# A change to a kernel

A Trainium2 kernel in raw Bass. Each change is traced through the code before it is run; then its result is given, and at the end why.

## The inputs

From the reference program:

~~~python
D_MODEL = 1024
BATCH = 1
SEQ = 512
DEPTH = 1
DEC_BATCH = 8
DEC_SEQ = 1
PAST_LEN = 1024
PAGE_SIZE = 128
MIX_WIDTH = D_MODEL
CONV_CH = MIX_WIDTH // 2
CONV_K = 31
HEAD_DIM = 64
N_HEADS = (MIX_WIDTH - CONV_CH) // HEAD_DIM
N_KV = 2
GQA_R = N_HEADS // N_KV
ROT_DIM = HEAD_DIM // 4
ROPE_THETA = 500000.0
CMP_LEN = 32
CMP_STRIDE = 16
CMP_HIDDEN = 2 * HEAD_DIM
SEL_BLOCK = 64
N_SEL = 16
WINDOW = 512
Q_BLOCK = 64
D_FF = 4 * D_MODEL
N_IN = 2 * CONV_CH + N_HEADS * HEAD_DIM + 6 * N_KV * HEAD_DIM + 3 * N_HEADS
EPS = 1e-6
NEG = -1e30
kernel_name = 'hymba_conformer_nsa_decode_step'
~~~

The reference program's inputs, by name, type and shape:

~~~text
x_prompt: float32 [1, 512, 1024]
x_sample: float32 [8, 1, 1024]
cache_k_cmp: float32 [1, 80, 128, 2, 64]
cache_v_cmp: float32 [1, 80, 128, 2, 64]
cache_k_sel: float32 [1, 80, 128, 2, 64]
cache_v_sel: float32 [1, 80, 128, 2, 64]
cache_k_win: float32 [1, 8, 512, 2, 64]
cache_v_win: float32 [1, 8, 512, 2, 64]
cache_conv: float32 [1, 8, 30, 512]
page_table: int32 [8, 8]
g_pre_mix: float32 [1, 1024]
w_in: float32 [1, 1024, 2328]
conv_w: float32 [1, 31, 512]
conv_b: float32 [1, 512]
conv_ln_g: float32 [1, 512]
conv_ln_b: float32 [1, 512]
cmp_k_w1: float32 [1, 32, 64, 128]
cmp_k_b1: float32 [1, 128]
cmp_k_w2: float32 [1, 128, 64]
cmp_k_pe: float32 [1, 32, 64]
cmp_v_w1: float32 [1, 32, 64, 128]
cmp_v_b1: float32 [1, 128]
cmp_v_w2: float32 [1, 128, 64]
cmp_v_pe: float32 [1, 32, 64]
w_out: float32 [1, 1024, 1024]
g_post_mix: float32 [1, 1024]
g_pre_ffn: float32 [1, 1024]
w_up: float32 [1, 1024, 4096]
w_down: float32 [1, 4096, 1024]
g_post_ffn: float32 [1, 1024]
~~~

## The kernel

This version passes the check below. Parts that the changes do not touch are left out, as marked.

~~~python
from contextlib import ExitStack
import numpy as np
import concourse.bass as bass
from concourse import mybir
F32 = mybir.dt.float32
F32R = mybir.dt.float32r
BF16 = mybir.dt.bfloat16
I32 = mybir.dt.int32
U32 = mybir.dt.uint32
ALU = mybir.AluOpType
ACT = mybir.ActivationFunctionType
AX = mybir.AxisListType
P = 128
D = 1024
KT = D // P
TP = 512
NS = 8
T = TP + NS
HT = T // 2
QT = TP // P
CH = 512
CT = CH // P
TAPS = 31
HD = 64
NH = 8
G = 2
# ... lines 27 to 31 left out
STRIDE = 16
NCH_S = PAST // STRIDE
NCH_P = TP // STRIDE
# ... lines 35 to 41 left out
V_GPRE, V_CB, V_LG, V_LB, V_GPOST, V_GPRE2, V_GPOST2 = 0, 8, 12, 16, 20, 28, 36
V_B1, V_CW, V_PE = 44, 46, 46 + CT * TAPS
N_VEC = V_PE + 32
C_ID, C_PERM, C_COS, C_SIN = 0, 128, 256, 256 + T
# ... lines 46 to 53 left out
C_J = C_OV + 16
C_CI = C_J + 14
C_PAR = C_CI + 2
N_C = C_PAR + 2
ROPE = (1, 0, 1, 0, 1, 0, 1, 1, 1, 1)
TOKSLOT = {0: 0, 1: 1, 2: 2, 4: 3}
# ... lines 60 to 65 left out
TV_SUM, TV_XC = 3, 4
TV_NRM = TV_XC + CT + 1
def hymba_step(nc, A):
    ctx = ExitStack()
    with ctx:
        def psum(name):
            return ctx.enter_context(nc.psum_tensor(name, [P, 2, 512], F32))
        def sem(name):
            return ctx.enter_context(nc.semaphore(name))
# ... lines 75 to 86 left out
        def sb(name, shape, dt=F32):
            return ctx.enter_context(nc.sbuf_tensor(name, shape, dt))
# ... lines 89 to 91 left out
        wL = [sb(f"wL{i}", [P, BW], F32R) for i in range(2)]
        vec = sb("vec", [P, N_VEC])
        ones = sb("ones", [P, 2, P])
# ... lines 95 to 100 stand in the diff
            [("cH", [P, CT, T], F32R), ("cL", [P, CT, T], F32R)],
            [("hcp", [P, 2, P], F32), ("ysm", [P, T], F32), ("ctmp", [P, CT, NS, TAPS], F32)],
# ... lines 103 to 107 left out
        cH, cL, hcp, ysm, ctmp = (a[n] for n in ("cH", "cL", "hcp", "ysm", "ctmp"))
        oH, oL, od = b["oH"], b["oL"], b["od"]
        rks, rkw = ([b[n][:, i, :] for i in range(2)] for n in ("rks", "rkw"))
        actH = [(cH if k < CT else oH)[:, k % CT, :] for k in range(KT)]
        actL = [(cL if k < CT else oL)[:, k % CT, :] for k in range(KT)]
# ... lines 113 to 123 left out
        ffn = [("hH", [P, 16, T], F32R), ("hL", [P, 16, T], F32R), ("fs", [P, KT, T], F32),
               ("r2", [P, T], F32), ("r4", [P, T], F32),
               ("rl0", [P, T], F32), ("rl1", [P, T], F32), ("h20", [P, T], F32), ("h21", [P, T], F32)]
        inproj = [("sg", [P, T], F32), ("zr0", [P, T], F32), ("zr1", [P, T], F32), ("zr2", [P, T], F32),
# ... lines 128 to 135 stand in the diff
                ("rawc0", [P, 2048], F32), ("rawc1", [P, 2048], F32),
                ("hc0", [P, XW], F32), ("hc1", [P, XW], F32)]
        attn = [("KTb0", [P, 1536], F32), ("KTb1", [P, 1536], F32), ("PT", [P, 832], F32), ("PTn", [8, 128], F32),
# ... lines 139 to 147 left out
        tail = [("mixT", [P, KT, T], F32)]
        out = {}
        with ExitStack() as pre:
            for name, shape, dt in base:
                out[name] = pre.enter_context(nc.sbuf_tensor(name, shape, dt))
            with ExitStack() as scope:
                for name, shape, dt in cmp_:
# ... lines 155 to 161 stand in the diff
        for name, shape, dt in ffn:
# ... lines 163 to 171 stand in the diff
        (KTb0, KTb1, PT, PTn, Ss, Sw, Pd, Sc0, pnT, im1, im2, sb0, tj, tg, gB, nw, dsm, Qc, Qpad,
         Pb0, Pb1, Pb2, PTb0, PTb1, Pc0, Pc1, PcT, smc, smx, sms, smr) = (out[n] for n, _, _ in attn)
# ... lines 174 to 177 left out
        def C(c0, n, p0=0, p1=P):
            return cst[p0:p1, c0 - C_PERM:c0 - C_PERM + n]
        PA, PB, PR, PS = psum("PA"), psum("PB"), psum("PR"), psum("PS")
        PZ = [PA, PB]
        s_vec, s_cst, s_x, s_misc, s_wg, s_pt, s_us = (sem(n) for n in (
            "vec_loaded", "const_loaded", "x_loaded", "w2_loaded", "wg_loaded", "pt_loaded", "us_loaded"))
        s_raw = [sem(f"block_loaded{i}") for i in range(2)]
        s_whi, s_split, s_wgs = sem("block_hi"), sem("block_split"), sem("wg_split")
        s_init, s_initd, s_idx = sem("pool_init"), sem("dve_init"), sem("idx_ready")
        s_grp = sem("group_done")
        s_gmm = sem("gates_done")
        s_sq, s_st, s_std, s_rinv = sem("squared"), sem("mean_fed"), sem("std_ready"), sem("rinv_ready")
        s_nt, s_nh, s_nl = sem("norm_tmp"), sem("norm_hi"), sem("norm_lo")
        s_sig, s_u, s_z = sem("sigmoid_ready"), sem("glu_ready"), sem("z_ready")
        s_rot, s_rot2, s_t1, s_rope = sem("rot_done"), sem("rot_used"), sem("cos_done"), sem("roped")
        s_tok, s_tokA, s_tokD, s_kzc = sem("tok_done"), sem("tok_evac_act"), sem("tok_evac_dve"), sem("kz_copied")
        s_gt, s_gtt, s_gtk = sem("gates_sig"), sem("gates_turned"), sem("gates_ready")
        s_out = sem("stores_done")
# ... lines 196 to 202 stand in the diff
        s_kt, s_ktA, s_ktD, s_sc = sem("k_turned"), sem("k_evac_act"), sem("k_evac_dve"), sem("scores_done")
        s_q = sem("q_padded")
        s_dA, s_dV, s_dP = sem("dec_act"), sem("dec_dve"), sem("dec_pe")
        s_dpv = sem("dec_pv")
        s_cS, s_cX, s_cP, s_cT, s_cE = (sem(n) for n in ("pc_scores", "pc_exp", "pc_probs", "pc_turned", "pc_evac"))
        s_cV = sem("pc_dve")
# ... lines 209 to 215 stand in the diff
        s_tv, s_ta, s_tp = sem("tail_dve"), sem("tail_act"), sem("tail_pe")
        s_evt = sem("tile_evacuated")
        s_scaled, s_res = sem("branch_scaled"), sem("residual_added")
        s_r = sem("mlp_scale_step")
        s_h2, s_hh, s_hl = sem("h_squared"), sem("h_hi"), sem("h_lo")
        s_fz = sem("fs_zeroed")
        s_y = sem("y_ready")
# ... lines 223 to 226 left out
        def _(sp):
            sp.dma_start(vec[:, :], A["vecs"]).then_inc(s_vec, 16)
# ... lines 229 to 236 stand in the diff
                sp.dma_start(wraw[slot][:, :], A_wblk[bass.ds(b, 1)].rearrange("o p n -> (o p) n"))\
                    .then_inc(s_raw[slot], 16)
            with sp.Fori(1, 6) as i:
                for s in range(2):
                    sp.wait_ge(s_split, 2 * i + s - 1)
                    load(s, 2 * i + s)
            sp.wait_ge(s_split, SPLITS(10))
            sp.dma_start(wraw[0][:, :], A_wblk[12]).then_inc(s_raw[0], 16)
            for b in (13, 14):
                sp.wait_ge(s_pcm, b - 12)
                sp.dma_start(wraw[b % 2][:, :], A_wblk[b]).then_inc(s_raw[b % 2], 16)
            with sp.Fori(0, (N_BLOCKS - 15) // 2) as i:
                for e in range(2):
                    sp.wait_ge(s_split, 12 + 2 * i + e)
                    load(1 - e, 15 + 2 * i + e)
            for k in range(KT):
                sp.wait_ge(s_y, k + 1)
                sp.dma_start(A["y_fm"][:, k, :], xT[:, k, :]).then_inc(s_out, 16)
            sp.wait_ge(s_out, 16 * (KT + 4))
            sp.wait_ge(s_tokst, 16 * 10)
            sp.wait_ge(s_kcd, 16 * 2)
# ... lines 258 to 269 stand in the diff
            pool.wait_ge(s_init, 6)
            def split(b, s, raw_count, n_split, free_sem=None, free_count=0):
                pool.wait_ge(s_raw[s], raw_count)
                if free_sem is not None:
                    pool.wait_ge(free_sem, free_count)
                pool.tensor_tensor(wH[s][:, :], wraw[s][:, :], zero[:, :].broadcast_to([P, BW]), ALU.add)\
                    .then_inc(s_whi, 1)
                pool.wait_ge(s_whi, n_split)
                pool.tensor_tensor(wL[s][:, :], wraw[s][:, :], wH[s][:, :].bitcast(F32), ALU.subtract)\
                    .then_inc(s_split, 1)
            pools_c = [A["pool_kc"], A["pool_vc"]]
            def gather(u):
                kv, pr = divmod(u, 4)
                if u >= 2:
                    pool.wait_ge(s_xt, 4 * (u - 1))
                pool.indirect_dma_start(rawc[u % 2][:, :], None, pools_c[kv],
                                        bass.IndirectOffsetOnAxis(ap=idx[:, pr:pr + 1], axis=0))\
# ... lines 287 to 294 stand in the diff
            gather(4)
            gather(5)
            gather(6)
            split(2, 0, 32, 3, s_cmm, 4)
            gather(7)
# ... lines 300 to 305 stand in the diff
                    split(2 * i + s, s, 16 * i + 16, 2 * i + s + 1, s_grp, 4 * i + 2 * s - 6)
            pool.wait_ge(s_wg, 16)
            pool.tensor_copy(wgH[:, :], wg[:, :]).then_inc(s_wgs, 1)
            pool.wait_ge(s_wgs, 1)
            pool.tensor_tensor(wgL[:, :], wg[:, :], wgH[:, :].bitcast(F32), ALU.subtract).then_inc(s_wgs, 1)
# ... lines 311 to 325 stand in the diff
                kv, b = divmod(i, NS)
                pool.indirect_dma_start(rks[i % 2][:, :], None, pools_s[kv],
# ... lines 328 to 343 left out
            for k in range(KT):
                pool.wait_ge(s_scaled, k + 1)
                pool.tensor_tensor(xT[:, k, :], xT[:, k, :], mixT[:, k, :], ALU.add).then_inc(s_res, 1)
# ... lines 347 to 350 left out
            for k in range(KT):
                pool.wait_ge(s_scaled, KT + k + 1)
                pool.tensor_tensor(xT[:, k, :], xT[:, k, :], fs[:, k, :], ALU.add).then_inc(s_y, 1)
        @block.scalar
        def _(act):
# ... lines 356 to 364 left out
            def root(norm):
                act.wait_ge(s_st, KT * (norm + 1))
                act.activation(rb[:, :].rearrange("p (a b) -> p a b", a=2), PS[:, :, 0:HT], ACT.Sqrt,
                               bias=epsc[:, :]).then_inc(s_std, 1)
            def x_evac(u, i):
                act.wait_ge(s_xt, 4 * u + i + 1)
                act.activation(XH[u % 2][:, 2 * i:2 * i + 2, 0:256],
                               PR[:, i % 2, :].rearrange("p (j n) -> p j n", j=2), ACT.Copy).then_inc(s_xh, 1)
            def gelu(u):
                kv = u // 4
                act.wait_ge(s_cmm, u + 1)
                act.wait_ge(s_bias, kv + 1)
                if u >= 2:
                    act.wait_ge(s_w2m, u - 1)
                act.activation(hc[u % 2][:, 0:256], PA[:, u % 2, 0:256], ACT.Gelu_apprx_tanh,
                               bias=biasc[:, kv:kv + 1]).then_inc(s_gelu, 1)
            act.wait_ge(s_vec, 32)
            for u in range(8):
# ... lines 383 to 385 left out
                if pr == 0:
                    act.wait_ge(s_pei, 2)
                    act.activation(XH[u % 2][:, :, 256:258], vec[:, V_PE + 16 * kv:V_PE + 16 * kv + 16]
                                   .rearrange("p (a j) -> p j a", a=2), ACT.Copy).then_inc(s_pe, 1)
                for i in range(4):
                    x_evac(u, i)
                if 2 <= u < 6:
                    act.wait_ge(s_x, 16)
                    for k in (2 * u - 4, 2 * u - 3):
                        if k >= 2:
                            act.wait_ge(s_st, k - 1)
                        act.activation(sq[k % 2][:, :], xT[:, k, :], ACT.Square).then_inc(s_sq, 1)
                if u == 6:
                    act.wait_ge(s_init, 6)
# ... lines 400 to 411 stand in the diff
                dst = vtok[:, (c - 3) // 2] if c in (3, 5) else ktok[:, TOKSLOT[c]]
                act.activation(dst[:, 0:QT, :], PS[:, 0, :].rearrange("p (t d) -> p t d", t=QT), ACT.Copy)\
                    .then_inc(s_tokA, 1)
            def store_tok(c):
                act.wait_ge(s_tokA, c + 1)
                act.wait_ge(s_tokD, c + 1)
                src = vtok[:, (c - 3) // 2] if c in (3, 5) else ktok[:, TOKSLOT[c]]
                act.dma_start(A["p_rows"][c].rearrange("(t p) d -> p t d", p=P), src[:, 0:QT, :])\
                    .then_inc(s_kcd if c < 2 else s_tokst, 16)
                dst = A["s_rows"][c] if c < 4 else A["s_win"][c - 4][:, WIN - 1, :]
                act.dma_start(dst, src[0:NS, QT, :]).then_inc(s_tokst, 16)
            def kz_copies(bi, kfi):
                act.wait_ge(s_rope, kfi + 1)
                for g in range(G):
# ... lines 426 to 432 stand in the diff
                        act.wait_ge(s_grp, n + 1)
                        if n >= 2:
# ... lines 435 to 437 left out
                else:
                    z = n - 8
                    act.wait_ge(s_grp, n + 1)
                    if z >= 3:
# ... lines 442 to 451 stand in the diff
                        kz_copies(1, 2)
# ... lines 453 to 459 left out
            act.dma_start(A["pconv"], uP[:, :, TP:TP + TAPS - 1]).then_inc(s_out, 16)
# ... lines 461 to 480 stand in the diff
                if b >= 2:
                    act.wait_ge(s_sc, b - 1)
                act.wait_ge(s_kt, 3 * b + 1)
# ... lines 484 to 504 stand in the diff
            act.wait_ge(s_dV, DV_CMAX)
            act.activation(Sc0[:, 0:63], PB[0:64, 1, 0:63], ACT.Exp, bias=dsm[:, 0:1], accum_out=dsm[:, 1:2])\
# ... lines 507 to 511 left out
            act.activation(Ss[:, 0:PAST + 1], Ss[:, 0:PAST + 1], ACT.Exp, bias=dsm[:, 8:9], accum_out=dsm[:, 9:10])\
# ... lines 513 to 518 stand in the diff
            for g in range(G):
                h = slice(g * HD, (g + 1) * HD)
                act.activation(oH[h, :, TP:T],
                               PS[h, 0, 0:64].rearrange("p (b g r) -> p g r b", b=NS, g=G)[:, g], ACT.Copy)\
                    .then_inc(s_dA, 1)
            for i in range(QT):
# ... lines 525 to 527 left out
                act.activation(PcT[:, :, i * P:(i + 1) * P],
                               PR[:, i % 2, 0:256].rearrange("p (a q) -> p a q", a=2), ACT.Copy).then_inc(s_cE, 1)
            for s in range(N_UNITS + 2):
                if s < N_UNITS:
# ... lines 532 to 535 left out
                    act.activation(Pb[s % 3][:, 0:(i + 1) * P], PZ[s // 2 % 2][:, s % 2, 0:(i + 1) * P], ACT.Exp,
                                   bias=smx[:, s:s + 1], accum_out=sms[:, s:s + 1]).then_inc(s_ex, 1)
# ... lines 538 to 580 left out
        def _(dve):
# ... lines 582 to 592 left out
            for i, X in enumerate((XH[0], XH[1], XL[0], XL[1])):
                ins = dve.memset(X[:, :, 256:XW].bitcast(U32), 0)
# ... lines 595 to 600 left out
            for u in range(8):
                kv, pr = divmod(u, 4)
                if pr == 0:
                    dve.wait_ge(s_pel, 2)
                    dve.wait_ge(s_pe, kv + 1)
                    dve.tensor_tensor(XL[u % 2][:, :, 256:258], vec[:, V_PE + 16 * kv:V_PE + 16 * kv + 16]
                                      .rearrange("p (a j) -> p j a", a=2), XH[u % 2][:, :, 256:258].bitcast(F32),
                                      ALU.subtract).then_inc(s_pec, 1)
                for i in range(4):
                    c = slice(2 * i, 2 * i + 2)
                    dve.wait_ge(s_xh, 4 * u + i + 1)
                    dve.tensor_tensor(XL[u % 2][:, c, 0:256], PR[:, i % 2, :].rearrange("p (j n) -> p j n", j=2),
                                      XH[u % 2][:, c, 0:256].bitcast(F32), ALU.subtract).then_inc(s_xl, 1)
                if pr == 1:
                    dve.wait_ge(s_cmm, u)
                    dve.tensor_tensor(biasc[:, kv:kv + 1], PA[:, (u - 1) % 2, 256:257],
                                      vec[:, V_B1 + kv:V_B1 + kv + 1], ALU.add).then_inc(s_bias, 1)
# ... lines 618 to 621 left out
                if u >= 6:
                    for k in range(4 * (u - 6), 4 * (u - 5)):
                        if k >= 2:
                            dve.wait_ge(s_nl, k - 1)
                        dve.scalar_tensor_tensor(out=sq[k % 2][:, :], in0=xT[:, k, :],
                                                 scalar=vec[:, V_GPRE + k:V_GPRE + k + 1], in1=rb[:, :],
                                                 op0=ALU.mult, op1=ALU.mult).then_inc(s_nt, 1)
                        if k >= 1:
                            norm_lo(k - 1)
# ... lines 631 to 640 stand in the diff
            last = {}
            def conv(t, n):
                for _ in range(n):
                    k = taps_done[t]
                    if k == TAPS:
                        return
                    taps_done[t] += 1
                    w = vec[:, V_CW + t * TAPS + k:V_CW + t * TAPS + k + 1]
                    for hf in range(2):
                        c0 = hf * 256
                        src, dst = uP[:, t, k + c0:k + c0 + 256], yC[:, t, c0:c0 + 256]
                        if k == 0:
                            ins = dve.tensor_scalar(dst, src, w, vec[:, V_CB + t:V_CB + t + 1], ALU.mult, ALU.add)
                        else:
                            dve.wait_ge(s_tap, last[t, hf])
                            ins = dve.scalar_tensor_tensor(out=dst, in0=src, scalar=w, in1=dst, op0=ALU.mult,
                                                           op1=ALU.add)
# ... lines 658 to 663 stand in the diff
                nrope[0] += 1
                dve.wait_ge(s_z, z + 1)
                if j >= 1:
                    dve.wait_ge(s_rope, j)
                dve.tensor_tensor(t1[:, :], zr[z % 3][:, :], C(C_COS, T), ALU.mult).then_inc(s_t1, 1)
                dve.wait_ge(s_rot, j + 1)
                dve.tensor_tensor(t2[:, :].rearrange("p (a b) -> p a b", a=2), PR[:, :, 0:HT],
                                  C(C_SIN, T).rearrange("p (a b) -> p a b", a=2), ALU.mult).then_inc(s_rot2, 1)
                dve.wait_ge(s_t1, j + 1)
                dve.wait_ge(s_rot2, j + 1)
# ... lines 674 to 679 stand in the diff
                dve.tensor_tensor(dst, t1[:, :], t2[:, :], ALU.add).then_inc(s_rope, 1)
# ... lines 681 to 684 left out
            for n in range(N_Z + 2):
                if n < 8:
                    if n % 2 == 1:
# ... lines 688 to 692 left out
                        dve.tensor_tensor(uP[:, t, TAPS - 1 + HT:TAPS - 1 + TP], PB[:, 1, 0:TP - HT], sg[:, HT:TP],
                                          ALU.mult).then_inc(s_u, 1)
# ... lines 695 to 698 left out
                else:
                    z = n - 8
                    if 1 <= z <= 10 and ROPE[z - 1]:
# ... lines 702 to 736 stand in the diff
                dve.tensor_copy(kcBD[h, g * 32:(g + 1) * 32], PS[h, 0, g * 32:(g + 1) * 32]).then_inc(s_w2e, 1)
            dve.wait_ge(s_w2m, 10)
            for rr in range(2):
# ... lines 740 to 750 stand in the diff
                if b >= 2:
                    dve.wait_ge(s_sc, b - 1)
                dve.wait_ge(s_kt, 3 * b + 2)
                dve.tensor_copy(KTb[b % 2][:, 512:1024], PR[:, 1, :]).then_inc(s_ktD, 1)
# ... lines 755 to 758 left out
            for g in range(G):
                h = slice(g * HD, (g + 1) * HD)
                src = qT[h, :, TP:T]
# ... lines 762 to 778 stand in the diff
                nv[0] += 1
# ... lines 780 to 816 left out
            for bi, S_, n_, o, na in ((1, Sw, WIN, 4, 4), (0, Ss, PAST, 8, 5)):
# ... lines 818 to 820 left out
                v(dve.tensor_scalar(S_[:, 0:n_ + 1], S_[:, 0:n_ + 1], dsm[:, o + 3:o + 4], gB[:, 1 + bi:2 + bi],
                                    ALU.mult, ALU.mult))
                v(dve.tensor_scalar(nw[:, bi, :], C(C_BM, 8, 0, 64), S_[:, n_:n_ + 1], None, ALU.mult))
            assert nv[0] == DV_P
# ... lines 825 to 830 stand in the diff
                v(dve.tensor_tensor(oL[h, :, TP:T],
                                    PS[h, 0, 0:64].rearrange("p (b g r) -> p g r b", b=NS, g=G)[:, g],
                                    oH[h, :, TP:T].bitcast(F32), ALU.subtract))
            nc_ = [0]
            def cv(ins):
                ins.then_inc(s_cV, 1)
# ... lines 837 to 943 left out
        def _(pe):
# ... lines 945 to 950 left out
            def group(s, c, pz, src_h, src_l, k0=0, first=True, last=True, nk=KT):
# ... lines 952 to 969 left out
            def turn_unit(u):
                pe.wait_ge(s_rc[u % 2], 16 * (u // 2 + 1))
                raw = rawc[u % 2][:, :].rearrange("p (g n) -> p g n", g=G)
                for i in range(4):
# ... lines 974 to 976 left out
                    for jj in range(2):
                        for g in range(G):
                            jp = 2 * i + jj
                            mm = pe.transpose(PR[:, f % 2, (jj * 2 + g) * P:(jj * 2 + g + 1) * P],
                                              raw[:, g, jp * P:(jp + 1) * P], ident[:, :])
                    mm.then_inc(s_xt, 1)
            def cmp_mm(u):
# ... lines 984 to 992 left out
                for t in range(16):
                    w = slice(t * P, (t + 1) * P)
                    sh = t // 8
                    for i, (W_, X_) in enumerate(((wH, XH), (wH, XL), (wL, XH))):
                        mm = pe.matmul(PA[:, u % 2, 0:N], W_[s][:, w], X_[u % 2][:, t % 8, sh:sh + N],
                                       start=(t == 0 and i == 0), stop=(t == 15 and i == 2))
                mm.then_inc(s_cmm, 1)
# ... lines 1000 to 1006 stand in the diff
                for g in range(G):
                    if u < 4:
                        mm = pe.matmul(PS[g * HD:(g + 1) * HD, u % 2, 0:P], w2[:, 0, :], h[:, g * P:(g + 1) * P],
# ... lines 1010 to 1015 left out
            for u in range(9):
# ... lines 1017 to 1020 left out
                if 2 <= u < 6:
# ... lines 1022 to 1024 left out
                    feed_tile(2 * u - 3, PB)
                if u >= 2:
                    cmp_out(u - 2)
# ... lines 1028 to 1036 stand in the diff
                mm.then_inc(s_rot, 1)
            def turn_tok(c):
                if ROPE[c]:
                    j = sum(ROPE[:c])
                    pe.wait_ge(s_rope, j + 1)
                    src = kf[j % 2]
                else:
                    pe.wait_ge(s_z, c + 1)
                    src = zr[c % 3]
# ... lines 1046 to 1050 left out
                pe.transpose(PS[0:NS, 1, 0:P], src[:, TP:T], ident[:, :]).then_inc(s_tok, 1)
            pe.wait_ge(s_nl, KT)
            for n in range(N_Z):
# ... lines 1054 to 1062 left out
                elif n >= 10:
                    pe.wait_ge(s_z, n - 2 - 8 + 1)
                group(b % 2, c, PZ[n % 2], actH, actL)
                if n == 0:
                    cmp_out(7)
# ... lines 1068 to 1073 stand in the diff
            pe.wait_ge(s_z, 9)
            for hf in range(2):
# ... lines 1076 to 1085 left out
            for t in range(QT):
                pe.transpose(PS[:, 0, t * 24:(t + 1) * 24], gT[:, t * P:(t + 1) * P], ident[0:24, 0:24])
# ... lines 1088 to 1104 stand in the diff
                                   start=(t == 0), stop=(t == 15))
                mm.then_inc(s_pcm, 1)
# ... lines 1107 to 1112 left out
            pe.wait_ge(s_gelu, 10)
            for rr in range(2):
# ... lines 1115 to 1124 stand in the diff
                    if b >= 1:
                        pe.wait_ge(s_ktA if q == 0 else s_ktD, 2 * b - 1 if q == 0 else b)
# ... lines 1127 to 1135 left out
            def key_scores(b):
                pe.wait_ge(s_ktA, 2 * b + 2)
# ... lines 1138 to 1145 stand in the diff
                pe.matmul(PA[0:64, 1, :], q, KTb[b % 2][:, 512:1024], start=f, stop=l)
                pe.matmul(PB[0:64, 0, :], q, KTb[b % 2][:, 1024:1536], start=f, stop=l)
                pe.matmul(PB[0:64, 1, 0:64], q, kcS[:, b * 64:(b + 1) * 64], start=f, stop=l).then_inc(s_sc, 1)
            pe.wait_ge(s_w2e, 14)
# ... lines 1150 to 1162 stand in the diff
            for bi in range(2):
                pe.matmul(PS[0:64, 1, bi * 8:bi * 8 + 8], Qc[:, :], knew[:, bi, :], start=True, stop=True)
            pe.matmul(PS[0:64, 1, 16:40], C(C_EB, 64, 0, 8), gtok[0:8, QT, :], start=True, stop=True).then_inc(s_sc, 1)
            pe.wait_ge(s_dV, DV_PN)
            pe.transpose(PR[0:64, 0, 0:64], Sc0[:, :], ident[0:64, 0:64]).then_inc(s_dP, 1)
            pe.wait_ge(s_dV, DV_PN + 1)
            pe.matmul(PR[0:64, 1, 0:16], pnT[:, :], C(C_OV, 16, 0, 64), start=True, stop=True).then_inc(s_dP, 1)
            pe.wait_ge(s_dV, DV_PN + 2)
            pe.matmul(PR[0:64, 0, 64:80], C(C_RS, 64, 0, 64), im1[:, :], start=True, stop=True).then_inc(s_dP, 1)
# ... lines 1172 to 1182 left out
            for b in range(NS):
# ... lines 1184 to 1192 left out
                pe.matmul(o, PT[:, 768 + b * 8:768 + b * 8 + 8], vcS[:, b // 2, :], start=False, stop=False)
                for bi in range(2):
# ... lines 1195 to 1200 stand in the diff
            mm.then_inc(s_dP, 1)
            def pc_scores(i):
                for r in range(R):
# ... lines 1204 to 1209 stand in the diff
                    pe.wait_ge(s_cE, i - 1)
                for rp in range(2):
                    mm = pe.transpose(PR[:, i % 2, rp * P:(rp + 1) * P], Pc[i % 2][:, rp * P:(rp + 1) * P], ident[:, :])
# ... lines 1213 to 1297 left out
def kernel(**inputs):
# ... lines 1299 to 1360 left out
    consts = np.concatenate(
# ... lines 1362 to 1372 left out
    ins = {"wblk": wblk, "wgate": wgate, "vecs": vecs, "consts": consts, "x_fm": tiles(xs.T), "us0": us0,
# ... lines 1374 to 1382 left out
    for kv in range(2):
        outs[f"s_win{kv}"] = (NS, WIN, P)
    nc = bacc.Bacc("TRN2", target_bir_lowering=False, num_devices=1)
    arrays, A = {}, {}
    for name, v in ins.items():
        v = np.ascontiguousarray(v)
        arrays[name + "_dram"] = v
        A[name] = nc.dram_tensor(name + "_dram", v.shape, mybir.dt.from_np(v.dtype), kind="ExternalInput").ap()
    for name, shape in outs.items():
        A[name] = nc.dram_tensor(name + "_dram", shape, F32, kind="ExternalOutput").ap()
    for base, n in (("p_rows", 6), ("s_rows", 4), ("s_win", 2)):
        A[base] = [A[f"{base}{i}"] for i in range(n)]
# ... lines 1395 to 1406 left out
~~~

## The check

Each version is built for the chip and then run in the instruction-level simulator with its race detector on. The run must end, and the outputs must be finite and agree with the reference within bounds. A version can fail by a data race, a semaphore race, a deadlock, NaN or inf, wrong values, a read of memory that it has not written, or a refusal by the build. The simulator fills memory that was never written with NaN and refuses most reads of bytes that still belong to an earlier tile.

## Change 1, to the kernel above

~~~diff
--- before.py
+++ after.py
@@ -95,6 +95,7 @@
         epsc = sb("epsc", [P, 1])
         zero = sb("zero", [P, 1])
         ident = sb("ident", [P, P])
+        swap = sb("swap", [P, P])
         sq = [sb(f"sq{i}", [P, T]) for i in range(2)]
         rb = sb("rb", [P, T])
         a = region(
@@ -128,8 +129,7 @@
                   ("t1", [P, T], F32), ("t2", [P, T], F32), ("kf0", [P, T], F32), ("kf1", [P, T], F32),
                   ("ktok", [P, 4, QT + 1, P], F32), ("gT", [24, T], F32),
                   ("wg", [P, KT * 24], F32), ("wgH", [P, KT * 24], F32R), ("wgL", [P, KT * 24], F32R),
-                  ("pch0", [NCH_P, 2048], F32)]
-        pcmp = [("pch1", [NCH_P, 2048], F32), ("space_of_z", [P, 32], F32), ("XP", [P, 2, 8, 130], F32)]
+                  ("XP", [P, 2, 8, 130], F32)]
         XW = 260
         cmp_ = [("XH0", [P, KT, XW], F32R), ("XH1", [P, KT, XW], F32R),
                 ("XL0", [P, KT, XW], F32R), ("XL1", [P, KT, XW], F32R),
@@ -155,7 +155,7 @@
                     out[name] = scope.enter_context(nc.sbuf_tensor(name, shape, dt))
             for name, shape, dt in mixer:
                 out[name] = pre.enter_context(nc.sbuf_tensor(name, shape, dt))
-            for group in (inproj, pcmp, attn, tail):
+            for group in (inproj, attn, tail):
                 with ExitStack() as scope:
                     for name, shape, dt in group:
                         out[name] = scope.enter_context(nc.sbuf_tensor(name, shape, dt))
@@ -163,9 +163,8 @@
             out[name] = sb(name, shape, dt)
         (cst, identb, maskb, uS, w2, biasc, kcBD, vcBD, kcS, vcS, pt_i, idx) = (out[n] for n, _, _ in base)
         (uP, yC, qT, kz, knew, vtok, gtok) = (out[n] for n, _, _ in mixer)
-        (sg, zr0, zr1, zr2, t1, t2, kf0, kf1, ktok, gT, wg, wgH, wgL, pch0) = (out[n] for n, _, _ in inproj)
+        (sg, zr0, zr1, zr2, t1, t2, kf0, kf1, ktok, gT, wg, wgH, wgL, XP) = (out[n] for n, _, _ in inproj)
         zr, kf = [zr0, zr1, zr2], [kf0, kf1]
-        pch, XP = [pch0, out["pch1"]], out["XP"]
         XH, XL = [out["XH0"], out["XH1"]], [out["XL0"], out["XL1"]]
         rawc = [out["rawc0"], out["rawc1"]]
         hc = [out["hc0"], out["hc1"]]
@@ -196,7 +195,6 @@
         s_kcd = sem("kcmp_stored")
         s_tap, s_ys = sem("conv_step"), sem("conv_sample")
         s_rc = [sem(f"cmp_raw_loaded{i}") for i in range(2)]
-        s_rp = [sem(f"cmp_prompt_loaded{i}") for i in range(2)]
         s_xt, s_xh, s_xl, s_pe, s_cmm = sem("x_turned"), sem("x_hi"), sem("x_lo"), sem("pe_col"), sem("cmp_unit")
         s_bias, s_gelu, s_w2m, s_w2e = sem("cmp_bias"), sem("gelu_done"), sem("cmp_out"), sem("cmp_out_used")
         s_dec = [sem(f"dec_loaded{i}") for i in range(2)]
@@ -209,7 +207,7 @@
         s_pei, s_pel, s_pec = sem("xh_zeroed"), sem("xl_zeroed"), sem("pe_col_lo")
         s_tokst = sem("tokens_stored")
         s_init2 = sem("mixer_zeroed")
-        s_xpz, s_xp, s_pcm = sem("prompt_x_zeroed"), sem("prompt_x"), sem("prompt_cmp")
+        s_swp, s_xp, s_pcm = sem("prompt_swapped"), sem("prompt_x"), sem("prompt_cmp")
         s_S, s_mx, s_ex, s_pn, s_T, s_ev, s_pv, s_oh, s_ol = (sem(n) for n in (
             "att_scores", "att_max", "att_exp", "att_norm", "att_turned", "att_evac", "att_pv", "att_ohi", "att_olo"))
         s_sm = sem("att_small")
@@ -229,8 +227,13 @@
             sp.dma_start(ident[:, :], A["consts"][:, 0:P]).then_inc(s_vec, 16)
             sp.dma_start(wraw[0][:, :], A_wblk[0]).then_inc(s_raw[0], 16)
             sp.dma_start(w2[:, :, :], A["w2"]).then_inc(s_misc, 16)
+            sp.dma_start(swap[:, 0:64], A["consts"][:, 64:P]).then_inc(s_misc, 16)
+            sp.dma_start(swap[:, 64:P], A["consts"][:, 0:64]).then_inc(s_misc, 16)
+            sp.wait_ge(s_rc[0], 16)
             sp.dma_start(xT[:, :, :], A["x_fm"]).then_inc(s_x, 16)
             sp.dma_start(wraw[1][:, :], A_wblk[1]).then_inc(s_raw[1], 16)
+            sp.dma_start(cst[:, 0:C_CI - C_PERM], A["consts"][:, P:C_CI]).then_inc(s_cst, 16)
+            sp.dma_start(C(C_PAR, 2), A["consts"][:, C_PAR:C_PAR + 2]).then_inc(s_cst, 16)
             sp.dma_start(wg[:, :], A["wgate"]).then_inc(s_wg, 16)
             sp.dma_start(uS[:, :, :, :], A["us0"]).then_inc(s_us, 16)
             def load(slot, b):
@@ -258,12 +261,11 @@
         @block.gpsimd
         def _(pool):
             pool.dma_start(pt_i[:, :], A["pt_rep"]).then_inc(s_pt, 16)
-            pool.dma_start(cst[:, :], A["consts"][:, P:N_C]).then_inc(s_cst, 16)
+            pool.dma_start(C(C_CI, 2), A["consts"][:, C_CI:C_CI + 2]).then_inc(s_pt, 16)
             for t_, v in ((ones[:, 0, :], 1.0 / D), (ones[:, 1, :], 1.0 / CH), (epsc[:, :], EPS),
                           (zero[:, :], 0.0), (kcBD[:, :], 0.0), (vcBD[:, :, :], 0.0)):
                 pool.memset(t_, v).then_inc(s_init, 1)
-            pool.wait_ge(s_pt, 16)
-            pool.wait_ge(s_cst, 16)
+            pool.wait_ge(s_pt, 32)
             pool.tensor_scalar(idx[:, 0:4], pt_i[:, 0:4], 8.0, C(C_CI, 1), ALU.mult, ALU.add).then_inc(s_idx, 1)
             pool.tensor_scalar(idx[:, 4:12], pt_i[:, 4:12], 16.0, C(C_CI + 1, 1), ALU.mult, ALU.add)\
                 .then_inc(s_idx, 1)
@@ -287,8 +289,8 @@
                     .then_inc(s_rc[u % 2], 16)
             pool.wait_ge(s_idx, 2)
             gather(0)
+            split(0, 0, 16, 1)
             gather(1)
-            split(0, 0, 16, 1)
             gather(2)
             gather(3)
             split(1, 1, 16, 2)
@@ -300,6 +302,7 @@
             pool.wait_ge(s_cmm, 8)
             pool.memset(uP[:, :, 0:TAPS - 1], 0.0).then_inc(s_init2, 1)
             split(3, 1, 32, 4, s_cmm, 8)
+            pool.memset(XP[:, :, :, 64:130], 0.0).then_inc(s_init2, 1)
             pool.memset(kz[:, :, :, :], 0.0).then_inc(s_init2, 1)
             with pool.Fori(2, 4) as i:
                 for s in range(2):
@@ -311,15 +314,6 @@
             split(8, 0, 16 * 5, 9, s_grp, 10)
             split(9, 1, 16 * 5, 10, s_grp, 12)
             split(10, 0, 16 * 6, 11, s_grp, 14)
-            def prompt_chunks(kv):
-                rows_ = A["p_rows"][kv].rearrange("(c j) n -> c j n", j=STRIDE)
-                for g in range(G):
-                    pool.dma_start(pch[kv][:, g * 1024:(g + 1) * 1024].rearrange("c (j d) -> c j d", j=STRIDE),
-                                   rows_[:, :, g * HD:(g + 1) * HD]).then_inc(s_rp[kv], 16)
-            pool.wait_ge(s_kcd, 32)
-            prompt_chunks(0)
-            pool.wait_ge(s_rope, 7)
-            prompt_chunks(1)
             pool.wait_ge(s_gmm, 1)
             pools_s, wins = [A["pool_ks"], A["pool_vs"]], [A["win_k"], A["win_v"]]
             def dec_load(i):
@@ -400,12 +394,12 @@
                     act.wait_ge(s_st, KT)
                     act.activation(rb[:, :].rearrange("p (a b) -> p a b", a=2), PB[:, :, 0:HT], ACT.Sqrt,
                                    bias=epsc[:, :]).then_inc(s_std, 1)
-                if u >= 1:
-                    gelu(u - 1)
                 if u >= 6:
                     for k in range(4 * (u - 6), 4 * (u - 5)):
                         act.wait_ge(s_nt, k + 1)
                         act.activation(actH[k], sq[k % 2][:, :], ACT.Copy).then_inc(s_nh, 1)
+                if u >= 1:
+                    gelu(u - 1)
             gelu(7)
             def tok_evac(c):
                 act.wait_ge(s_tok, c + 1)
@@ -426,7 +420,18 @@
                     h = slice(g * HD, (g + 1) * HD)
                     act.activation(kz[h, bi, g, :], kf[kfi % 2][h, 0:TP], ACT.Copy).then_inc(s_kzc, 1)
                 act.activation(knew[:, bi, :], kf[kfi % 2][:, TP:T], ACT.Copy).then_inc(s_kzc, 1)
-            act.wait_ge(s_init2, 2)
+            def prompt_chunks():
+                act.wait_ge(s_rope, 1)
+                act.wait_ge(s_z, 2)
+                act.wait_ge(s_swp, 1)
+                for kv, own in enumerate((kf[0], zr[1])):
+                    for jj in range(2):
+                        h = slice(jj * HD, (jj + 1) * HD)
+                        for g, src in ((jj, own[h, 0:TP]), (1 - jj, PR[h, kv, :])):
+                            act.activation(XP[h, kv, :, g * 32:(g + 1) * 32],
+                                           src.rearrange("p (c t j) -> p t c j", t=8, j=2)[:, :, :, jj], ACT.Copy)\
+                                .then_inc(s_xp, 1)
+            act.wait_ge(s_init2, 3)
             for n in range(N_Z):
                 if n < 8:
                     if n % 2 == 0:
@@ -442,10 +447,14 @@
                         if ROPE[z - 3]:
                             act.wait_ge(s_rot, sum(ROPE[:z - 2]))
                             act.wait_ge(s_t1, sum(ROPE[:z - 2]))
+                        if z == 4:
+                            act.wait_ge(s_xp, 8)
                         if z - 3 < 6 and not ROPE[z - 3]:
                             act.wait_ge(s_tok, z - 2)
                     act.activation(zr[z % 3][:, :].rearrange("p (a b) -> p a b", a=2), PZ[n % 2][:, :, 0:HT],
                                    ACT.Copy, scale=(HD ** -0.5 if z >= 6 else 1.0)).then_inc(s_z, 1)
+                    if z == 2:
+                        prompt_chunks()
                     if z == 4:
                         kz_copies(0, 1)
                     if z == 6:
@@ -461,20 +470,10 @@
             act.dma_start(A["sconv"], uS[:, :, :, 1:TAPS]).then_inc(s_out, 16)
             for kv in range(2):
                 act.dma_start(A["s_win"][kv][:, 0:WIN - 1, :], A["win_rows"][kv][:, 1:WIN, :]).then_inc(s_out, 16)
-            act.wait_ge(s_xpz, 1)
-            for kv in range(2):
-                act.wait_ge(s_xt, 32 + kv + 1)
-                act.activation(XP[:, kv, :, 0:64], PR[:, kv, :].rearrange("p (j n) -> p j n", j=8), ACT.Copy)\
-                    .then_inc(s_xp, 1)
             for kv in range(2):
                 act.wait_ge(s_pcm, kv + 1)
                 act.activation(hcp[:, kv, 0:64], PA[:, kv, 0:64], ACT.Gelu_apprx_tanh, bias=biasc[:, kv:kv + 1])\
                     .then_inc(s_gelu, 1)
-            for t in range(CT):
-                act.wait_ge(s_tv, TV_XC + t)
-                if t >= 2:
-                    act.wait_ge(s_tp, t)
-                act.activation(sq[t % 2][:, :], yC[:, t, :], ACT.Square).then_inc(s_ta, 1)
             act.wait_ge(s_tokst, 16 * 10)
             act.wait_ge(s_kcd, 32)
             def keys_evac(b):
@@ -484,21 +483,8 @@
                 act.activation(KTb[b % 2][:, 0:512], PR[:, 0, :], ACT.Copy).then_inc(s_ktA, 1)
                 act.wait_ge(s_kt, 3 * b + 3)
                 act.activation(KTb[b % 2][:, 1024:1536], PS[:, 0, :], ACT.Copy).then_inc(s_ktA, 1)
-            keys_evac(0)
-            act.wait_ge(s_tp, 1 + CT)
-            act.activation(rb[:, :].rearrange("p (a b) -> p a b", a=2), PA[:, :, 0:HT], ACT.Sqrt, bias=epsc[:, :])\
-                .then_inc(s_ta, 1)
-            for b in range(1, NS):
+            for b in range(NS):
                 keys_evac(b)
-                t = b - 1
-                if t < CT:
-                    act.wait_ge(s_tv, TV_NRM + t)
-                    if t >= 2:
-                        act.wait_ge(s_tv, TV_NRM + CT + t - 2)
-                    act.activation(sq[t % 2][:, :], yC[:, t, :], ACT.Silu, scale=vec[:, V_LG + t:V_LG + t + 1],
-                                   bias=vec[:, V_LB + t:V_LB + t + 1]).then_inc(s_ta, 1)
-                    act.wait_ge(s_ta, CT + 2 + 2 * t)
-                    act.activation(actH[t], sq[t % 2][:, :], ACT.Copy).then_inc(s_ta, 1)
             act.wait_ge(s_sc, NS + 1)
             act.activation(Ss[:, 0:PAST].rearrange("p (a b) -> p a b", a=2), PA[0:64, :, :], ACT.Copy).then_inc(s_dA, 1)
             act.activation(Sw[:, 0:WIN], PB[0:64, 0, :], ACT.Copy).then_inc(s_dA, 1)
@@ -513,6 +499,22 @@
                 .then_inc(s_dA, 1)
             act.wait_ge(s_dP, DP_PT)
             act.activation(PT[:, 0:512], PR[:, 0, :], ACT.Copy).then_inc(s_dA, 1)
+            for t in range(CT):
+                act.wait_ge(s_tv, TV_XC + t)
+                if t >= 2:
+                    act.wait_ge(s_tp, t)
+                act.activation(sq[t % 2][:, :], yC[:, t, :], ACT.Square).then_inc(s_ta, 1)
+            act.wait_ge(s_tp, 1 + CT)
+            act.activation(rb[:, :].rearrange("p (a b) -> p a b", a=2), PB[:, :, 0:HT], ACT.Sqrt, bias=epsc[:, :])\
+                .then_inc(s_ta, 1)
+            for t in range(CT):
+                act.wait_ge(s_tv, TV_NRM + t)
+                if t >= 2:
+                    act.wait_ge(s_tv, TV_NRM + CT + t - 2)
+                act.activation(sq[t % 2][:, :], yC[:, t, :], ACT.Silu, scale=vec[:, V_LG + t:V_LG + t + 1],
+                               bias=vec[:, V_LB + t:V_LB + t + 1]).then_inc(s_ta, 1)
+                act.wait_ge(s_ta, CT + 2 + 2 * t)
+                act.activation(actH[t], sq[t % 2][:, :], ACT.Copy).then_inc(s_ta, 1)
             act.wait_ge(s_dpv, NS)
             act.activation(od[:, :].rearrange("p (a b) -> p a b", a=2), PA[0:8, :, :], ACT.Copy).then_inc(s_dA, 1)
             act.wait_ge(s_dP, DP_OT)
@@ -631,10 +633,10 @@
             norm_lo(KT - 1)
             cmp_out_evac(6)
             cmp_out_evac(7)
-            dve.wait_ge(s_cst, 16)
+            dve.wait_ge(s_cst, 32)
             dve.tensor_copy(identb[:, :], ident[:, :]).then_inc(s_initd, 1)
             dve.tensor_copy(maskb[:, :], C(C_MASK, P)).then_inc(s_initd, 1)
-            dve.wait_ge(s_init2, 2)
+            dve.wait_ge(s_init2, 3)
             dve.wait_ge(s_us, 16)
             taps_done = [0] * CT
             steps = [0]
@@ -658,6 +660,11 @@
                         ins.then_inc(s_tap, 1)
                         steps[0] += 1
                         last[t, hf] = steps[0]
+            def conv_some(n):
+                for _ in range(n):
+                    left = [t for t in range(CT) if taps_done[t] < TAPS]
+                    if left:
+                        conv(left[0], 1)
             nrope = [0]
             def rope(z):
                 j = nrope[0]
@@ -674,6 +681,7 @@
                 if j < 3:
                     if j == 2:
                         dve.wait_ge(s_tok, 1)
+                        dve.wait_ge(s_xp, 8)
                     dst = kf[j % 2][:, :]
                 else:
                     dst = qT[:, j - 3, :]
@@ -702,35 +710,12 @@
                         rope(z - 1)
                     if 2 <= z < 8:
                         tok_evac_s(z - 2)
-                    conv(z // 3 if z < 9 else 3, 6)
+                    if z < 9:
+                        conv(z // 3, 5)
             dve.wait_ge(s_gtt, 1)
             dve.tensor_copy(gtok[:, 0:QT, :], PS[:, 0, 0:96].rearrange("p (t j) -> p t j", t=QT)).then_inc(s_gtk, 1)
             dve.tensor_copy(gtok[0:NS, QT, :], PS[0:NS, 0, 96:120]).then_inc(s_gtk, 1)
             dve.wait_ge(s_rope, 7)
-            dve.wait_ge(s_kzc, 6)
-            dve.memset(XP[:, :, :, 64:130], 0.0).then_inc(s_xpz, 1)
-            for t in range(CT):
-                conv(t, TAPS)
-            for t in range(CT):
-                w = vec[:, V_CW + t * TAPS:V_CW + (t + 1) * TAPS].unsqueeze(1).broadcast_to([P, NS, TAPS])
-                dve.tensor_tensor(ctmp[:, t], uS[:, t, :, :], w, ALU.mult).then_inc(s_ys, 1)
-            dve.wait_ge(s_ys, CT)
-            dve.tensor_reduce(yC[:, :, TP:T], ctmp[:, :, :, :], AX.X, ALU.add).then_inc(s_ys, 1)
-            dve.wait_ge(s_ys, CT + 1)
-            dve.tensor_tensor(yC[:, :, TP:T], yC[:, :, TP:T],
-                              vec[:, V_CB:V_CB + CT].unsqueeze(2).broadcast_to([P, CT, NS]), ALU.add).then_inc(s_ys, 1)
-            tv = [0]
-            def tvi(ins, wait=True):
-                ins.then_inc(s_tv, 1)
-                tv[0] += 1
-                if wait:
-                    dve.wait_ge(s_tv, tv[0])
-            dve.wait_ge(s_tap, 2 * TAPS * CT)
-            dve.wait_ge(s_ys, CT + 2)
-            tvi(dve.tensor_tensor(ysm[:, :], yC[:, 0, :], yC[:, 1, :], ALU.add))
-            tvi(dve.tensor_tensor(ysm[:, :], ysm[:, :], yC[:, 2, :], ALU.add))
-            tvi(dve.tensor_tensor(ysm[:, :], ysm[:, :], yC[:, 3, :], ALU.add))
-            assert tv[0] == TV_SUM
             dve.wait_ge(s_w2m, 9)
             for g in range(G):
                 h = slice(g * HD, (g + 1) * HD)
@@ -740,11 +725,6 @@
                 for g in range(G):
                     h = slice(rr * 64 + g * 32, rr * 64 + (g + 1) * 32)
                     dve.tensor_copy(vcBD[h, rr, g * HD:(g + 1) * HD], PS[h, 1, 0:HD]).then_inc(s_w2e, 1)
-            dve.wait_ge(s_tp, 1)
-            for t in range(CT):
-                y3 = yC[:, t, :].rearrange("p (a b) -> p a b", a=2)
-                tvi(dve.tensor_tensor(y3, y3, PB[:, :, 0:HT], ALU.subtract), wait=False)
-            assert tv[0] == TV_XC - 1 + CT
             dve.wait_ge(s_tokst, 16 * 10)
             dve.wait_ge(s_kcd, 32)
             def keys_evac(b):
@@ -762,17 +742,9 @@
                 dve.tensor_copy(Qc[h, :].rearrange("p (b g r) -> p g r b", b=NS, g=G)[:, g], src).then_inc(s_q, 1)
                 dve.tensor_copy(Qpad[h, :].rearrange("p (b s) -> p s b", b=NS)[:, g * R:(g + 1) * R, :], src)\
                     .then_inc(s_q, 1)
-            dve.wait_ge(s_ta, CT + 1)
-            tvi(dve.reciprocal(rb[:, :], rb[:, :]))
-            for t in range(CT):
-                tvi(dve.tensor_tensor(yC[:, t, :], yC[:, t, :], rb[:, :], ALU.mult), wait=False)
-            assert tv[0] == TV_NRM - 1 + CT
             for b in range(1, NS):
                 keys_evac(b)
-                t = b - 2
-                if 0 <= t < CT:
-                    dve.wait_ge(s_ta, CT + 1 + 2 * (t + 1))
-                    tvi(dve.tensor_tensor(actL[t], sq[t % 2][:, :], actH[t].bitcast(F32), ALU.subtract), wait=False)
+                conv_some(4)
             nv = [0]
             def v(ins):
                 ins.then_inc(s_dV, 1)
@@ -825,6 +797,40 @@
             dve.wait_ge(s_dP, DP_PT)
             v(dve.tensor_copy(PT[:, 512:832], PR[:, 1, 0:320]))
             v(dve.tensor_copy(PTn[:, :], PS[0:8, 0, 0:128]))
+            conv_some(TAPS * CT)
+            for t in range(CT):
+                w = vec[:, V_CW + t * TAPS:V_CW + (t + 1) * TAPS].unsqueeze(1).broadcast_to([P, NS, TAPS])
+                dve.tensor_tensor(ctmp[:, t], uS[:, t, :, :], w, ALU.mult).then_inc(s_ys, 1)
+            dve.wait_ge(s_ys, CT)
+            dve.tensor_reduce(yC[:, :, TP:T], ctmp[:, :, :, :], AX.X, ALU.add).then_inc(s_ys, 1)
+            dve.wait_ge(s_ys, CT + 1)
+            dve.tensor_tensor(yC[:, :, TP:T], yC[:, :, TP:T],
+                              vec[:, V_CB:V_CB + CT].unsqueeze(2).broadcast_to([P, CT, NS]), ALU.add).then_inc(s_ys, 1)
+            tv = [0]
+            def tvi(ins, wait=True):
+                ins.then_inc(s_tv, 1)
+                tv[0] += 1
+                if wait:
+                    dve.wait_ge(s_tv, tv[0])
+            dve.wait_ge(s_tap, 2 * TAPS * CT)
+            dve.wait_ge(s_ys, CT + 2)
+            tvi(dve.tensor_tensor(ysm[:, :], yC[:, 0, :], yC[:, 1, :], ALU.add))
+            tvi(dve.tensor_tensor(ysm[:, :], ysm[:, :], yC[:, 2, :], ALU.add))
+            tvi(dve.tensor_tensor(ysm[:, :], ysm[:, :], yC[:, 3, :], ALU.add))
+            assert tv[0] == TV_SUM
+            dve.wait_ge(s_tp, 1)
+            for t in range(CT):
+                y3 = yC[:, t, :].rearrange("p (a b) -> p a b", a=2)
+                tvi(dve.tensor_tensor(y3, y3, PB[:, :, 0:HT], ALU.subtract), wait=False)
+            assert tv[0] == TV_XC - 1 + CT
+            dve.wait_ge(s_ta, CT + 1)
+            tvi(dve.reciprocal(rb[:, :], rb[:, :]))
+            for t in range(CT):
+                tvi(dve.tensor_tensor(yC[:, t, :], yC[:, t, :], rb[:, :], ALU.mult), wait=False)
+            assert tv[0] == TV_NRM - 1 + CT
+            for t in range(CT):
+                dve.wait_ge(s_ta, CT + 1 + 2 * (t + 1))
+                tvi(dve.tensor_tensor(actL[t], sq[t % 2][:, :], actH[t].bitcast(F32), ALU.subtract), wait=False)
             dve.wait_ge(s_dA, 9)
             for g in range(G):
                 h = slice(g * HD, (g + 1) * HD)
@@ -1000,7 +1006,7 @@
             def cmp_out(u):
                 pe.wait_ge(s_gelu, u + 1)
                 if u == 0:
-                    pe.wait_ge(s_misc, 16)
+                    pe.wait_ge(s_misc, 48)
                 if u >= 2:
                     pe.wait_ge(s_w2e, u - 1)
                 h = hc[u % 2]
@@ -1028,9 +1034,11 @@
             def rot(z, j):
                 pe.wait_ge(s_z, z + 1)
                 if j == 0:
-                    pe.wait_ge(s_cst, 16)
+                    pe.wait_ge(s_cst, 32)
                 else:
                     pe.wait_ge(s_rot2, j)
+                if j == 1:
+                    pe.wait_ge(s_xp, 8)
                 for hf in range(2):
                     mm = pe.matmul(PR[:, hf, 0:HT], C(C_PERM, P), zr[z % 3][:, hf * HT:(hf + 1) * HT],
                                    start=True, stop=True)
@@ -1068,6 +1076,12 @@
                 z = n - 8
                 if z >= 1 and ROPE[z - 1]:
                     rot(z - 1, sum(ROPE[:z - 1]))
+                if z == 2:
+                    pe.wait_ge(s_rope, 1)
+                    pe.wait_ge(s_z, 2)
+                    for kv, src in enumerate((kf[0], zr[1])):
+                        mm = pe.matmul(PR[:, kv, :], swap[:, :], src[:, 0:TP], start=True, stop=True)
+                    mm.then_inc(s_swp, 1)
                 if 2 <= z < 8:
                     turn_tok(z - 2)
             pe.wait_ge(s_wgs, 2)
@@ -1088,17 +1102,9 @@
             pe.transpose(PS[0:NS, 0, 96:120], gT[:, TP:T], ident[0:24, 0:24]).then_inc(s_gtt, 1)
             pe.wait_ge(s_rope, 7)
             for kv in range(2):
-                pe.wait_ge(s_rp[kv], 32)
-                pw = pch[kv][:, :].rearrange("p (g n) -> p g n", g=G)
-                for jp in range(8):
-                    for g in range(G):
-                        mm = pe.transpose(PR[:, kv, (jp * 2 + g) * 32:(jp * 2 + g + 1) * 32],
-                                          pw[:, g, jp * P:(jp + 1) * P], ident[0:NCH_P, 0:NCH_P])
-                mm.then_inc(s_xt, 1)
-            for kv in range(2):
                 s = (B_PK + kv) % 2
                 pe.wait_ge(s_raw[s], 16 * ((B_PK + kv) // 2 + 1))
-                pe.wait_ge(s_xp, kv + 1)
+                pe.wait_ge(s_xp, 8)
                 for t in range(16):
                     sh = t // 8
                     mm = pe.matmul(PA[:, kv, 0:P], wraw[s][:, t * P:(t + 1) * P], XP[:, kv, t % 8, sh:sh + P],
@@ -1115,10 +1121,6 @@
                 mm = pe.matmul(PS[rr * 64:(rr + 1) * 64, 1, 0:HD], hcp[:, 1, 0:64], w2[:, 1, :],
                                start=True, stop=True)
             mm.then_inc(s_w2m, 1)
-            pe.wait_ge(s_tv, TV_SUM)
-            for hf in range(2):
-                mm = pe.matmul(PB[:, hf, 0:HT], ones[:, 1, :], ysm[:, hf * HT:(hf + 1) * HT], start=True, stop=True)
-            mm.then_inc(s_tp, 1)
             def turn_keys(b):
                 pe.wait_ge(s_dec[b % 2], 32 * (b // 2 + 1))
                 for q in range(2):
@@ -1138,8 +1140,6 @@
                 pe.wait_ge(s_ktD, b + 1)
                 if b == 0:
                     pe.wait_ge(s_q, 6)
-                    pe.wait_ge(s_tv, TV_XC - 1 + CT)
-                    pe.wait_ge(s_ta, CT + 1)
                 q = Qpad[:, b * 64:(b + 1) * 64]
                 f, l = b == 0, b == NS - 1
                 pe.matmul(PA[0:64, 0, :], q, KTb[b % 2][:, 0:512], start=f, stop=l)
@@ -1150,13 +1150,6 @@
             for b in range(NS + 1):
                 if b < NS:
                     turn_keys(b)
-                if b == 0:
-                    for t in range(CT):
-                        pe.wait_ge(s_ta, t + 1)
-                        for hf in range(2):
-                            mm = pe.matmul(PA[:, hf, 0:HT], ones[:, 1, :], sq[t % 2][:, hf * HT:(hf + 1) * HT],
-                                           start=(t == 0), stop=(t == CT - 1))
-                        mm.then_inc(s_tp, 1)
                 if b >= 1:
                     key_scores(b - 1)
             pe.wait_ge(s_kzc, 6)
@@ -1195,6 +1188,20 @@
                     mm = pe.matmul(o, PTn[0:8, bi * 64 + b * 8:bi * 64 + b * 8 + 8], vtok[0:8, bi, QT, :],
                                    start=False, stop=(bi == 1))
                 mm.then_inc(s_dpv, 1)
+                if b == 3:
+                    pe.wait_ge(s_tv, TV_SUM)
+                    for hf in range(2):
+                        mm = pe.matmul(PB[:, hf, 0:HT], ones[:, 1, :], ysm[:, hf * HT:(hf + 1) * HT],
+                                       start=True, stop=True)
+                    mm.then_inc(s_tp, 1)
+                if b == 5:
+                    pe.wait_ge(s_tv, TV_XC - 1 + CT)
+                    for t in range(CT):
+                        pe.wait_ge(s_ta, t + 1)
+                        for hf in range(2):
+                            mm = pe.matmul(PB[:, hf, 0:HT], ones[:, 1, :], sq[t % 2][:, hf * HT:(hf + 1) * HT],
+                                           start=(t == 0), stop=(t == CT - 1))
+                        mm.then_inc(s_tp, 1)
             pe.wait_ge(s_dA, 7)
             for b in range(NS):
                 mm = pe.transpose(PS[:, 0, b * 8:(b + 1) * 8], od[:, b * P:(b + 1) * P], ident[0:8, 0:8])
@@ -1204,6 +1211,7 @@
                     mm = pe.matmul(PZ[i // 2][:, i % 2, r * 64:(r + 1) * 64], qT[:, r, i * P:(i + 1) * P], kcBD[:, :],
                                    start=True, stop=True)
                 mm.then_inc(s_cS, 1)
+            pe.wait_ge(s_ta, CT + 1)
             def pc_turn(i):
                 pe.wait_ge(s_cV, 9 * i + 9)
                 if i >= 2:
~~~

### Trace

1. Hunks in order.
 - New `swap` [P,P] F32, 512 B per partition. XP moves from `pcmp` into `inproj` and replaces `pch0`; `pcmp`, `pch` and `s_rp` go.
 - `s_xpz` becomes `s_swp`.
 - SP: two swap DMAs on `s_misc`; a wait on `s_rc[0]`; two cst DMAs on `s_cst`. Pool: the C_CI columns on `s_pt`.
 - Pool: `split(0)` moves ahead of `gather(1)`; XP memset on `s_init2`; `prompt_chunks` by DMA removed.
 - ACT: gelu after norm_hi; new `prompt_chunks` from kf[0], zr[1] and PR; LayerNorm steps move behind the decode PT copy, with sqrt from PB.
 - DVE: waits to 32 and 3, `conv_some`, a new `s_xp` wait in rope; conv tail and LayerNorm moved late.
 - PE: `s_misc` 48, `s_cst` 32, swap matmuls into PR at z==2, prompt transposes removed, LayerNorm matmuls in PB at b==3 and b==5, and a wait on `s_ta`.

2. Load counts. w2 plus two swap DMAs give 48, and cmp_out(0) waits 48 on the PE, long before the swap matmul. cst gets columns 0:C_CI-C_PERM and C_PAR:C_PAR+2 from SP (32) and C_CI:C_CI+2 from Pool (`s_pt` 16+16). N_C = C_PAR+2 and C_PAR = C_CI+2, so the three pieces tile cst. The index arithmetic waits `s_pt` 32; rot j==0 and DVE wait `s_cst` 32. Every printed reader has its bytes.

3. Could SP's `wait_ge(s_rc[0], 16)` hang, or be met by another increment? gather(0) needs only `s_idx`, which needs `s_pt` and memsets. gather(2), on the same semaphore, waits `s_xt` 4, which PE raises after its own wait for 16. So 16 is gather(0) alone. wraw[0] is issued before the wait, so split(0) can run.

4. Does XP in its new place overlap cmp_ tiles? cmp_ holds 4*8320 + 2*8192 + 2*1040 = 51744 B after base. The mixer is about 39168 B and eight inproj tiles of 2080 B reach 55808; ktok, gT and the wg tiles reach about 70432, where XP starts. It clears cmp_, and the memset also follows `s_cmm` 8. The attn group later covers XP, but DVE attn writes follow `s_w2m`, ACT ones follow `s_pcm` 2, both after PE's XP reads. Growth is 512 B for swap and 128 B for XP; base and other lines are left out, so no total can be formed.

5. Is the new XP content the old layout? Formerly partition jj*64+d, column (t, g*32+c) held token c*16+2t+jj, dim d of head g. Now `src.rearrange("p (c t j) -> p t c j", t=8, j=2)` gives c=32 and token 16c+2t+jj. On half jj, own holds head jj and the swap holds head 1-jj, since swap columns 0:64 are ident columns 64:128. Source and destination partitions both equal h. Row 0 comes from kf[0] (ROPE[0]=1, j=0) and row 1 from zr[1], as in turn_tok. Columns 64:130 are zeroed, covering reads up to sh+P=129. ACT waits `s_init2` 3. The content agrees.

6. PR around the swap. At n=10, ROPE[1]=0, so no rot is issued. rot(0)'s PR result is read by DVE rope(0), and PE waits `s_rope` 1. The swap writes two banks of 512 fp32 each. ACT waits `s_swp` 1 before reading them. The next PR writer is rot(2), j==1, which waits `s_xp` 8. kf[0] is rewritten at rope j==2 after `s_xp` 8; zr[1] at z==4 likewise. PE's swap reads precede `s_swp` and hence `s_xp`.

7. Does z==2 deadlock? ACT has posted `s_z` 3 before prompt_chunks. PE needs `s_rope` 1 and `s_z` 2; DVE rope(0) at n=9 needs `s_z` 1 and `s_rot` 1, both earlier. ACT's eight copies then give `s_xp` 8. No cycle appears.

8. gelu(u-1) now follows norm_hi. At u=6 ACT waits `s_nt` 1..4 from DVE u=6. The evacuations after the loop are 6 and 7, so the loop handles up to 5; taken as unit u-2, DVE u=6 needs cmp_out(4) and gelu(4), done at ACT u=5. At u=7 it needs gelu(5), done at the end of ACT u=6. cmp_mm(6) uses the PA bank freed by gelu(4). Lines 618 to 621 are left out; the printed dependencies do not cycle.

9. Removed waits in key_scores b==0 and the DVE `s_kzc` 6. PA's last reader is the hcp gelu, covered by `s_gelu` 10. PB's z=9 evacuation is covered through `s_rope` 7. PR's last readers, rope and prompt_chunks, precede `s_rope` 7, and PS is covered by `s_w2e` 14. The old `s_kzc` wait guarded XP over kf. KTb tiles end near 51456, below kf0 at about 51648. PT and Ss do overlap kf, but those writes follow PE's `s_kzc` 6 through `s_dP` and `s_sc`.

10. Late LayerNorm counts. Sum steps make `s_tv` 3; PE at b==3 writes PB and posts `s_tp` 1. Centering makes 4..7. PE at b==5 waits 7, so DVE has finished reading PB. ACT squares wait 4..7; t=2 waits `s_tp` 2, when sq[0] has been consumed. `s_tp` ends at 5; sqrt makes `s_ta` 5; reciprocal makes `s_tv` 8; products make 9..12, matching TV_NRM=9. Silu 0 makes `s_ta` 6, its copy 7, and DVE lo waits 7, then 9, 11, 13. Silu 2 waits `s_tv` 13, which is lo 0. All match.

11. Does the interleave block? ACT reaches Square after its PT copy and does not wait `s_dpv` 8 until all LayerNorm is done. DVE finishes its PT copies before conv_some, so PE can pass b=0..3 and stop only for DVE. PE resumes b=4, 5, then squares, then 6, 7. `od` in PA is untouched. Decode readers of PB precede `s_tv` 3 on DVE, or the PT step on ACT.

12. PB is rewritten by pc_scores(2) and (3). ACT's sqrt reads PB; the new `pe.wait_ge(s_ta, CT + 1)` before pc_turn and the calls needs 5, which is sqrt itself. The Trainium skill's PSUM page treats two engines in one bank and quadrant as an error; `pe.wait_ge(s_dA, 7)`, raised by ACT's `od` copy after the sqrt, already keeps them apart, and this wait does so again.

13. cH overlays hcp, ysm and ctmp. actH[t] is written after `s_tv` 9, later than the ctmp reduction, the ysm matmul and the hcp reads. ctmp starts about 3104 B in, past hcp.

14. conv totals: in the changed lines 9 visits of 5 taps, then 7*4, then the remainder up to 124; `last[t, hf]` orders each tap, and `s_tap` 248 is waited. The wait for uP itself lies in left-out lines; every moved tap runs later than before.

15. No printed line leads to a fault. The riskiest access is the swap through PR between two rope rotations, closed by `pe.wait_ge(s_xp, 8)` at j==1. Unseen space and left-out waits remain the residual doubt. The forecast is a pass.

Verdict before the run: it passes the check (chance of passing: 79 in 100).

### Result

The version passed the check.

## Why change 1 passed

A near version failed with a data race:

~~~text
RaceCondition: Single-core race (core 0)
READ(zr1) without proper synchronization with prior op WRITE(zr1) which is Activation instruction #65, but this READ is only synchronized with Activation instructions through #64.
Prior Instruction I-600 : ACT Activation wait:S[group_done]>=10 out=[dt.float32@zr1_set:[[520, 128], [1, 520]]] in=[dt.float32@PB_set:[[1024, 128], [512, 2], [1, 260]], 0, 1, 0] func=ActivationFunctionType.Copy  update:S[z_ready]++1
[cut]
~~~

From that version to this one:

~~~diff
--- before.py
+++ after.py
@@ -423,4 +423,5 @@
             def prompt_chunks():
                 act.wait_ge(s_rope, 1)
+                act.wait_ge(s_z, 2)
                 act.wait_ge(s_swp, 1)
                 for kv, own in enumerate((kf[0], zr[1])):
@@ -1078,4 +1079,5 @@
                 if z == 2:
                     pe.wait_ge(s_rope, 1)
+                    pe.wait_ge(s_z, 2)
                     for kv, src in enumerate((kf[0], zr[1])):
                         mm = pe.matmul(PR[:, kv, :], swap[:, :], src[:, 0:TP], start=True, stop=True)
~~~

The easiest break is the second input of the swap, `zr[1]`. The loop `for kv, src in enumerate((kf[0], zr[1]))` makes the PE read a tile that ACT wrote one step earlier, at z=1. `pe.wait_ge(s_rope, 1)` covers only `kf[0]`: `rope(0)` waits for `s_z` 1, which is the z=0 evacuation. The PE's own wait at n=10, `pe.wait_ge(s_z, n - 2 - 8 + 1)`, is also for 1. The evacuation into `zr1` raises `s_z` to 2, so only `pe.wait_ge(s_z, 2)` orders it before the swap.

The near version lacks exactly that line and its ACT twin. Its message names the write to `zr1`, `wait:S[group_done]>=10`, which is the n=9 evacuation, Activation #65. It says the read is synchronised only through #64, likely the z=0 evacuation. The reader is cut off; it is likely the PE matmul, since ACT's copies wait for `s_swp`.

The deciding rule comes from the message: a read must be synchronised with the write before it. ACT's own read also gets `act.wait_ge(s_z, 2)`. The Trainium skill's overview says engines meet only through semaphores, so on a chip the PE could read `zr1` early (not run).

The trace in hindsight. The trace reached the pass but did not pick the real risk. Step 7 quotes "PE needs `s_rope` 1 and `s_z` 2" only to test for deadlock, and step 6 orders only the later rewrite of `zr[1]`. No step asks what orders the z=1 write before the swap reads it, and step 15 calls the swap through PR the riskiest access. The LayerNorm counts in step 10 recount correctly: `s_tv` 3, 7, 8, 12 and `s_ta` 5, 6, 7, 13. Steps 4 and 9 rest on mixer and attn shapes in left-out lines, and steps 8, 11 and 12 partly on left-out waits or calls. The pass settles the space doubt and, for this build in the simulator, the left-out waits.

To carry over. When one new loop reads two buffers filled at different steps, check for each buffer that the wait's count reaches that buffer's own write; here `s_rope` 1 vouches for `kf[0]`, while `zr[1]` needs `s_z` 2.
